# A change to a kernel

A Trainium2 kernel in raw Bass. Each change is traced through the code before it is run; then its result is given, and at the end why.

## The inputs

From the reference program:

~~~python
D_MODEL = 2048
BATCH = 1
SEQ = 256
DEPTH = 1
DEC_BATCH = 8
DEC_SEQ = 8
PAST_LEN = 2048
PAGE_SIZE = 128
HEAD_DIM = 128
N_HEADS = D_MODEL // HEAD_DIM
N_KV_HEADS = 4
GROUP = N_HEADS // N_KV_HEADS
KV_W = N_KV_HEADS * HEAD_DIM
CMP_LEN = 32
CMP_STRIDE = 16
CMP_SUB = CMP_LEN // CMP_STRIDE
CMP_HID = HEAD_DIM
SLC_LEN = 64
SLC_TOP = 16
N_LOCAL_BLOCKS = 2
WINDOW = 512
WIN_BLK = 128
SLC_Q_CHUNK = 64
CONV_DIM = D_MODEL
CONV_W = 3
D_FF = 4 * D_MODEL
N_KV_KINDS = 4
RMS_EPS = 1e-6
NEG = -1e30
SCALE = HEAD_DIM ** -0.5
W_IN_SPLITS = (N_HEADS * HEAD_DIM,) + (KV_W,) * 6 + (3 * N_HEADS,) + (CONV_DIM,) * 3 + (D_MODEL,) * 2
W_IN_COLS = sum(W_IN_SPLITS)
kernel_name = "nsa_shortconv_gated_hybrid_step"
~~~

## The kernel

This version passes the check below. Parts that the changes do not touch are left out, as marked.

~~~python
import concourse.bass as bass
from concourse import mybir
from contextlib import ExitStack
F32 = mybir.dt.float32
F32R = mybir.dt.float32r
I32 = mybir.dt.int32
ALU = mybir.AluOpType
ACT = mybir.ActivationFunctionType
AX = mybir.AxisListType
ds = bass.ds
P = 128
D = 2048
KT = D // P
NPR = 256
NB, NSTEP = 8, 8
NSM = NB * NSTEP
NT = NPR + NSM
NSEQ = 1 + NB
NH, NKV, GRP, HD = 16, 4, 4, 128
KVW = NKV * HD
PAST = 2048
PAGE = 128
NPAGE = PAST // PAGE
WIN = 512
CLEN, CSTR = 32, 16
NC_S = PAST // CSTR - 1
NC_P = NPR // CSTR - 1
# ... lines 28 to 39 left out
CH = KT // 2
POOL_STEPS = 18
CREDIT = 8
class Steps:
    def __init__(self, eng, sem, first=0):
        self.eng, self.sem, self.base, self.k, self.regs = eng, sem, first, 0, []
# ... lines 46 to 59 left out
    def leave(self, times):
        reg, per, before = self.regs.pop()
        assert self.k == per, f"{self.sem}: {self.k} steps in an iteration, {per} stated"
        self.k = before + per * times
def build_step(nc, A):
    ctx = ExitStack()
    with ctx:
        def at(name, shape, offset, dt=F32):
            return nc.alloc_sbuf_tensor_at("sb_" + name, shape, dt, offset=offset)
        def sem(name):
            return ctx.enter_context(nc.semaphore(name))
        def dram(name, shape):
            return nc.dram_tensor("scratch_" + name, shape, F32, kind="Internal").ap()
        TOK = KT * NT * 4
        A_SMALL = 16512
        A_HI = A_SMALL + 11776
        A_LO = A_HI + TOK
        A_Q = A_LO + TOK
# ... lines 78 to 84 stand in the diff
            n = 4
            for s in shape[1:]:
                n *= s
            o = used[0]
            used[0] = o + (n + 31) // 32 * 32
            assert used[0] <= A_HI
            return at(name, shape, o, dt)
        ident = small("ident", [P, P])
        ones = small("ones", [P, P])
        params = small("params", [P, 112])
# ... lines 95 to 110 stand in the diff
        act_lo = at("act_lo", [P, KT, NT], A_LO, F32R)
        z_hi = at("z_hi", [P, KT, NT], A_Q, F32R)
        z_lo = at("z_lo", [P, KT, NT], A_GA, F32R)
        hid_hi = at("hid_hi", [P, KT, NT], A_Q, F32R)
        hid_lo = at("hid_lo", [P, KT, NT], A_MX, F32R)
        qo = at("qo", [P, NH, NT], A_Q)
        kv = at("kv", [P, 24, NT], A_KV)
        ga = at("ga", [P, KT, NT], A_GA)
        mx = at("mx", [P, KT, NT], A_MX)
        x0 = at("x0", [P, KT, NT], A_KV)
        x1 = at("x1", [P, KT, NT], A_GA)
        sq = at("sq", [P, KT, NT], A_Q)
# ... lines 123 to 129 stand in the diff
        u_sb = at("u_sb", [P, 2, NT], A_CV + 2080 + 640)
        y_sb = at("y_sb", [P, 2, NT], A_CV + 2080 + 640 + 2560)
        z_sb = at("z_sb", [P, 2, NT], A_MX)
        gw_hi = at("gw_hi", [P, KT, P], A_Q, F32R)
        gw_lo = at("gw_lo", [P, KT, P], A_Q + 8192, F32R)
        gw = at("gw", [P, KT, P], A_KV)
        gT = at("gT", [48, NT], A_KV + 8192)
# ... lines 137 to 146 stand in the diff
        A_T2 = A_RING + 65536
        vc_out = at("vc_out", [NC_S, 2, P], A_T2)
        w2 = at("w2", [P, 2, P], A_T2 + 1024)
        A_P = A_RING
        w1p = at("w1p", [P, 2, 32, P], A_HI)
        w2p = at("w2p", [P, 2, P], A_HI + 32768)
        gelu_p = at("gelu_p", [P, 2, NKV, NC_P], A_HI + 33792)
        kc_p = at("kc_p", [P, NKV, NC_P], A_HI + 34304)
        vc_p = at("vc_p", [NC_P, NKV, P], A_HI + 34560)
        mask_p = at("mask_p", [P, 2, NPR], A_HI + 36608)
        mask_c = at("mask_c", [P, 2, NC_P], A_HI + 38656)
        vis = at("vis", [P, 2], A_HI + 38784)
# ... lines 159 to 212 left out
        bank = [ctx.enter_context(nc.psum_tensor(f"bank{i}", [P, 512], F32)) for i in range(8)]
        w_ada = A["w_ada"][0].rearrange("(t p) n -> p t n", p=P)
# ... lines 215 to 219 left out
        w_mlp2 = A["w_mlp2"][0].rearrange("(f t p) n -> f p t n", p=P, t=KT)
        cache = A["cache_nsa_kv"][0].rearrange("g p k h d -> g p k (h d)")
        win = A["state_win_kv"][0].rearrange("b (c p) k h d -> b p c k (h d)", p=P)
        kc_d = dram("kc", [NB, P, NKV, NC_S])
        vc_d = dram("vc", [NB, NC_S, NKV, P])
        x_d = dram("x", [P, KT, NT])
        g_d = dram("gates", [48, NSTEP, NB])
        s_rows = sem("start_rows_loaded")
        s_w1 = sem("compress_weights_loaded")
        s_const = sem("constants_made")
# ... lines 230 to 246 stand in the diff
        s_nsum = sem("square_sums_done")
        s_h = sem("operand_split_done")
        s_raw = [sem(f"weight_panel_loaded{i}") for i in range(2)]
        s_hi = sem("weight_hi_ready")
        s_lo = sem("weight_lo_ready")
        s_chunk = sem("chunk_multiplied")
        s_ev = sem("tile_taken_out")
# ... lines 254 to 264 left out
        s_xsp = sem("x_spilled")
        s_xadd = sem("x_tile_updated")
        s_xld = sem("x_back")
        s_xld1 = sem("x_back_after_attention")
        s_pool = sem("pool_chain")
# ... lines 270 to 275 stand in the diff
        s_sc = sem("scores_done")
        s_scev = sem("scores_copied")
        s_exp = sem("exps_done")
        s_pt = sem("probs_turned")
# ... lines 280 to 283 left out
        s_oev = sem("head_out_stored")
# ... lines 285 to 288 left out
        s_ktev = [sem("sample_bank_copied_act"), sem("sample_bank_copied_dve")]
        s_hidh = sem("hidden_hi_ready")
        s_ssc = sem("sample_scores_done")
        s_sev = sem("sample_scores_copied")
# ... lines 293 to 301 left out
        s_so = sem("sample_out_stored")
        s_sm = sem("sample_out_mixed")
        s_sot = sem("sample_out_turned")
        s_hid = sem("hidden_ready")
# ... lines 306 to 311 left out
        def _(sp):
            row_src = [
# ... lines 314 to 318 left out
                (rows[0:96, 1, :], A["b_ada"][0].rearrange("(t p) -> t p", p=P)),
# ... lines 320 to 323 left out
                (rows[0:32, 6, :], A["pe_cmp_k"][0]),
                (rows[0:32, 7, :], A["pe_cmp_v"][0]),
            ]
            for dst, src in row_src:
# ... lines 328 to 354 stand in the diff
                sp.wait_ge(s_lo, (2 * t if isinstance(t, int) else 2 * t[0] + 2 * t[1]) - 4 + CREDIT)
                sp.dma_start(raw[:, slot, :, :], src).then_inc(s_raw[slot], 16)
            def dense(t0, n, src):
                with sp.Fori(0, n // 4) as i:
                    for j in range(2):
                        panel((i * 4 + t0, 2 * j), src(i * 512 + 256 * j))
            with sp.Fori(0, 4) as i:
                for half in range(2):
                    for k, col in enumerate((COL_U, COL_C, COL_B)):
                        panel((i * 12 + T_CONV, 6 * half + 2 * k), w_in[:, :, ds(i * 512 + col + 256 * half, 256)])
# ... lines 365 to 371 left out
            sp.wait_ge(s_ev, T_WA + CREDIT)
            sp.dma_start(w1p[:, 0], A["w_cmp_k1"][0].rearrange("(r d) f -> d r f", d=P)).then_inc(s_w1, 16)
            sp.dma_start(w1p[:, 1], A["w_cmp_v1"][0].rearrange("(r d) f -> d r f", d=P)).then_inc(s_w1, 16)
            sp.dma_start(w2p[:, 0, :], A["w_cmp_k2"][0]).then_inc(s_w1, 16)
            sp.dma_start(w2p[:, 1, :], A["w_cmp_v2"][0]).then_inc(s_w1, 16)
            with sp.Fori(0, NKV) as h:
                for tt in range(3):
                    sp.wait_ge(s_rev, h * 6 + 2 * tt + 2 + CREDIT)
                    n = P if tt < 2 else NSM
                    kvo = A["out_kv_prompt"][0, 0, P * tt:P * tt + P] if tt < 2 else A["out_kv_sample"][0].rearrange("b s k h d -> (b s) k h d")
                    sp.dma_start(kvo[:, :, ds(h, 1), :].rearrange("t k a d -> t k (a d)"), rowsb[0:n, tt, 0:4, :]).then_inc(s_rowdma, 16)
                    if tt < 2:
                        wo = A["out_win_prompt"][0, 0, P * tt:P * tt + P]
                        sp.dma_start(wo[:, :, ds(h, 1), :].rearrange("t k a d -> t k (a d)"), rowsb[0:n, tt, 4:6, :]).then_inc(s_rowdma, 16)
                    else:
                        for b in range(NB):
# ... lines 388 to 393 stand in the diff
                sp.dma_start(krow[:, 2, :, :], win[ds(b, 1), :, :, 0, :].rearrange("a p c n -> p (a c) n")).then_inc(s_kd[2], 16)
                for c in range(4):
                    for pg in range(4):
                        page = sp.value_load(A["page_table"][ds(b, 1), 4 * c + pg:4 * c + pg + 1], min_val=0, max_val=A["cache_nsa_kv"].shape[1] - 1)
                        if pg == 0:
                            sp.wait_ge(s_ktr, b * 26 + (-14, -10, 4, 8)[c] + 2 * CREDIT)
                        sp.dma_start(krow[:, c % 2, pg, :],
                                     cache[ds(page, 1), :, 2, :].rearrange("a p n -> p (a n)")).then_inc(s_kd[c % 2], 16)
            sp.wait_ge(s_oev, 32 + CREDIT)
            sp.wait_ge(s_so, NB + CREDIT)
# ... lines 404 to 413 left out
            for tt in range(3):
# ... lines 415 to 417 left out
                else:
                    sp.dma_start(A["out_y_sample"].rearrange("b s n -> (b s) n"), y_rows[0:NSM, 0, :]).then_inc(s_out, 16)
            sp.wait_ge(s_out, 16 * 3)
            sp.wait_ge(s_rowdma, 16 * NKV * (5 + NB))
            sp.wait_ge(s_win, 16 * (NB + 2))
        @block.gpsimd
        def _(pool):
            chain = Steps(pool, s_pool)
            chain.did(pool.memset(ident[:, :], 0.0))
            pool.memset(ones[:, :], 1.0).then_inc(s_const, 1)
# ... lines 428 to 433 stand in the diff
            with pool.Fori(0, NB) as b:
                for kind in range(2):
                    for pair in range(2):
                        pool.wait_ge(s_cmp_ev, b * 4 + 2 * kind + pair + 1 + CREDIT)
                        pool.sem_inc(s_pass[2], 1)
                        if kind == 0:
                            pool.dma_start(kc_d[ds(b, 1), :, 2 * pair:2 * pair + 2, :].rearrange("a p h c -> p (a h) c"),
                                           kc_out[:, :, :]).then_inc(s_cmp_st[0], 16)
# ... lines 442 to 447 stand in the diff
            pool.dma_start(gate_s[:, :, :], g_d.rearrange("(r h) s b -> (h s) r b", r=3)).then_inc(s_gdma, 16)
            pool.wait_ge(s_ev, T_WA + CREDIT)
            m = Steps(pool, s_pool, chain.value())
            m.did(pool.memset(mask_p[:, :, :], 0.0))
# ... lines 452 to 454 left out
            for qt in range(2):
                m.did(pool.affine_select(out=mask_p[:, qt, :], in_=mask_p[:, qt, :], compare_op=ALU.is_ge, fill=NEG,
                                         base=P * qt, pattern=[[-1, NPR]], channel_multiplier=1))
                m.did(pool.affine_select(out=mask_c[:, qt, :], in_=mask_c[:, qt, :], compare_op=ALU.is_ge, fill=NEG,
                                         base=P * qt - CLEN + 1, pattern=[[-CSTR, NC_P]], channel_multiplier=1))
                m.did(pool.affine_select(out=vis[:, qt:qt + 1], in_=vis[:, qt:qt + 1], compare_op=ALU.is_ge, fill=0.0,
                                         base=P * qt - CLEN + 1, pattern=[[0, 1]], channel_multiplier=1))
            pool.wait_ge(s_oev, 32 + CREDIT)
# ... lines 463 to 475 left out
            pool.wait_ge(s_rowdma, 16 * NKV * (5 + NB))
            with pool.Fori(0, NB) as b:
                pool.wait_ge(s_spv, b * 2 + CREDIT)
                pool.sem_inc(s_pass[2], 1)
                pool.wait_ge(s_cmp_st[0], 16 * 2 * NB)
                pool.wait_ge(s_cmp_st[1], 16 * 2 * NB)
# ... lines 482 to 484 left out
                for c in range(4):
                    for pg in range(4):
                        page = pool.value_load(A["page_table"][ds(b, 1), 4 * c + pg:4 * c + pg + 1], min_val=0, max_val=A["cache_nsa_kv"].shape[1] - 1)
                        if pg == 0 and c == 2:
                            pool.wait_ge(s_spv, b * 2 + 1 + CREDIT)
                            pool.sem_inc(s_pass[2], 1)
                        pool.dma_start(vrow[:, c % 2, pg, :],
                                       cache[ds(page, 1), :, 3, :].rearrange("a p n -> p (a n)")).then_inc(s_vd[c % 2], 16)
            pool.wait_ge(s_m, 16)
            pool.dma_start(x1[:, :, :], x_d).then_inc(s_xld1, 16)
            pool.wait_ge(s_fin, 4)
            pool.dma_start(A["out_conv_prompt"][0, 0].rearrange("j (t p) -> j t p", p=P), cs_rows[0:2]).then_inc(s_win, 16)
            pool.dma_start(A["out_conv_sample"][0].rearrange("b j (t p) -> (b j) t p", p=P), cs_rows[2:18]).then_inc(s_win, 16)
        @block.scalar
# ... lines 499 to 528 stand in the diff
                nrm[0] += 1
                ready()
                for g in range(4):
                    act.activation(sq[:, 4 * g:4 * g + 4, :], x[:, 4 * g:4 * g + 4, :], ACT.Square).then_inc(s_sq, 1)
                act.wait_ge(s_nsum, 3 * n + 2)
                act.activation(rbc[:, :], rbc[:, :], ACT.Sqrt).then_inc(s_nsum, 1)
                if later:
                    for g in range(4):
                        act.wait_ge(s_zt, 4 * n + g + 1)
                        act.activation(act_hi[:, 4 * g:4 * g + 4, :], sq[:, 4 * g:4 * g + 4, :], ACT.Copy).then_inc(s_z, 1)
            norm_act(x0, lambda: act.wait_ge(s_xld, 16), True)
            def hi(i, per, t, ch):
                act.wait_ge(s_raw[(t // 2) % 2], i * (4 * per) + 16 * (t // 4 + 1))
                act.wait_ge(s_chunk, i * (2 * per) + 2 * t + ch - 3 + CREDIT)
                act.activation(w_hi[:, (2 * t + ch) % 4], raw[:, (t // 2) % 2, CH * ch:CH * ch + CH, P * (t % 2):P * (t % 2) + P],
                               ACT.Copy).then_inc(s_hi, 1)
# ... lines 545 to 564 left out
            def ev_conv(i, j):
                if j % 6 >= 4:
                    m = 2 * (j // 6) + j % 2
                    act.wait_ge(s_ev, i * 12 + T_CONV + j + 1 + CREDIT)
                    fence()
                    act.activation(z_hi[:, ds(i * 4 + m, 1), :], z_sb[:, j % 2, :].unsqueeze(1), ACT.Copy).then_inc(s_z, 1)
            dense_act(T_CONV, 48, ev_conv, per=12)
            act.wait_ge(s_cmp_st[0], 16 * 2 * NB)
            act.wait_ge(s_cmp_st[1], 16 * 2 * NB)
            def ev_to(dst, t0, func):
                def ev(i, j):
                    tile_done(i, t0 + j)
                    fence()
                    act.activation(dst[:, ds(i * 4 + j, 1), :], bank[j % 4][:, 0:NT].unsqueeze(1), func).then_inc(s_ev, 1)
# ... lines 579 to 584 left out
            act.wait_ge(s_ev, T_MA + CREDIT)
            act.activation(gw_hi[:, :, :], gw[:, :, :], ACT.Copy).then_inc(s_gate, 1)
# ... lines 587 to 589 left out
            dense_act(T_Q, 16, ev_to(qo, T_Q, ACT.Copy))
            act.wait_ge(s_gate, 7)
            act.wait_ge(s_gdma, 32)
            dense_act(T_KV, 24, ev_to(kv, T_KV, ACT.Copy), last=True)
            for kind in range(2):
                act.wait_ge(s_pe, 1 + kind)
                act.activation(gelu_p[:, kind], bank[6 + kind][:, 0:NKV * NC_P].rearrange("p (h c) -> p h c", h=NKV),
                               ACT.Gelu_apprx_tanh, bias=pe_col[:, kind:kind + 1]).then_inc(s_gelu, 1)
            with act.Fori(0, NKV) as h:
# ... lines 599 to 605 stand in the diff
                    act.activation(rowsb[0:rows_n, tt, k0:k0 + kn, :],
                                   bank[n % 2][0:rows_n, 0:kn * P].rearrange("p (k d) -> p k d", d=P), ACT.Copy).then_inc(s_rev, 1)
                act.wait_ge(s_scev, h * 10 + 10 + CREDIT)
                for u in range(8):
                    nk = P * (u % 2 + 1)
                    for br in range(2):
                        act.activation(S_p[:, u, br, 0:nk], S_p[:, u, br, 0:nk], ACT.Exp, scale=SCALE,
                                       bias=nmp[:, u, 1 + br:2 + br], accum_out=den[:, u, 1 + br:2 + br]).then_inc(s_exp, 1)
                    act.activation(S_c[:, u, :], S_c[:, u, :], ACT.Exp, scale=SCALE,
                                   bias=nmp[:, u, 0:1], accum_out=den[:, u, 0:1]).then_inc(s_exp, 1)
                for f in range(10):
                    act.wait_ge(s_pt, h * 10 + f + 1)
                    act.wait_ge(s_pv, h * 8 + (f - 3 if f >= 2 else 0) + CREDIT)
                    if f < 2:
                        act.activation(PTc[:, 4 * f:4 * f + 4, :], bank[6][0:NC_P, :].rearrange("p (u q) -> p u q", q=P),
                                       ACT.Copy).then_inc(s_ptev, 1)
                    else:
                        u = f - 2
                        tiles = (0, 2) if u % 2 == 0 else (0, 1, 2, 3)
                        if u % 2 == 0:
                            act.activation(PT[:, u % 2, 0:4:2, :], bank[f % 2][:, :].rearrange("p (k q) -> p k q", q=P)[:, 0:4:2, :],
                                           ACT.Copy).then_inc(s_ptev, 1)
                        else:
                            act.activation(PT[:, u % 2, :, :], bank[f % 2][:, :].rearrange("p (k q) -> p k q", q=P),
                                           ACT.Copy).then_inc(s_ptev, 1)
            with act.Fori(0, NB) as b:
# ... lines 632 to 634 left out
                for pc in range(5):
                    if pc == 1:
                        act.wait_ge(s_selp, b * 3 + 1)
                        act.activation(PTcs[:, :], bank[7][0:NC_S, 0:P], ACT.Copy).then_inc(s_sexp, 1)
                    for hd in range(0, NKV, 2):
                        act.wait_ge(s_ktr, b * 26 + 4 * pc + hd + 1 + 2 * CREDIT)
                        act.wait_ge(s_ssc, b * 6 + (pc if pc >= 2 else 0) + CREDIT)
                        act.activation(kT[:, pc % 2, hd, :], bank[0][:, :], ACT.Copy).then_inc(s_ktev[0], 1)
# ... lines 643 to 647 left out
                for f in range(0, 6, 2):
                    act.wait_ge(s_ktr, b * 26 + 20 + f + 1 + 2 * CREDIT)
                    act.activation(PTs[:, 4 * f:4 * f + 4, :], bank[0][:, :].rearrange("p (k q) -> p k q", q=P),
                                   ACT.Copy).then_inc(s_ktev[0], 1)
            def split_act(src, wait_for):
                wait_for()
                for g in range(4):
                    act.activation(act_hi[:, 4 * g:4 * g + 4, :], src[:, 4 * g:4 * g + 4, :], ACT.Copy).then_inc(s_z, 1)
            split_act(qo, lambda: (act.wait_ge(s_so, NB + CREDIT), act.wait_ge(s_oev, 32 + CREDIT)))
# ... lines 657 to 662 left out
            def mlp(f, last):
                def ev_hidden(i, j):
# ... lines 665 to 667 left out
                    act.activation(rl[:, j, :], bank[j][:, 0:NT], ACT.Relu).then_inc(s_ev, 1)
                    act.wait_ge(s_ev, n + T_MLP + j + 1 + CREDIT)
                    fence()
                    act.activation(hid_hi[:, ds(i * 4 + j, 1), :], rl[:, j, :].unsqueeze(1), ACT.Square).then_inc(s_hidh, 1)
# ... lines 672 to 677 left out
            for g in range(4):
                act.wait_ge(s_ftr, g + 1)
                act.activation(cs_rows[:, 4 * g:4 * g + 4, :], bank[g % 4][0:2 * NSEQ, :].rearrange("p (k q) -> p k q", q=P),
                               ACT.Copy).then_inc(s_fin, 1)
            for f in range(12):
# ... lines 683 to 687 left out
                act.activation(y_rows[0:n, tt % 2, 512 * g:512 * g + 512], bank[f % 4][0:n, :], ACT.Copy).then_inc(s_fev, 1)
        @block.tensor
        def _(pe):
            mm, tr = nc.tensor.matmul, nc.tensor.transpose
            pe.sem_inc(s_chunk, CREDIT)
            pe.sem_inc(s_kt_bank, 2 * CREDIT)
            pe.sem_inc(s_cmp_h, CREDIT)
            pe.sem_inc(s_ada_pe, CREDIT)
            pe.sem_inc(s_pv, CREDIT)
            pe.sem_inc(s_ktr, 2 * CREDIT)
            pe.sem_inc(s_ssc, CREDIT)
            pe.sem_inc(s_spv, CREDIT)
# ... lines 700 to 705 left out
            tr(bank[0][:, 320:352], rows[0:32, 7, :], ident[0:32, 0:32]).then_inc(s_tr, 1)
            for k in range(3):
                last = tr(bank[1][:, P * k:P * k + P], rows[:, 3 + k, :], ident[:, :])
            last.then_inc(s_tr, 1)
            for k in range(KT):
                if k >= 4:
                    pe.wait_ge(s_x0, k - 3)
                for tt in range(3):
                    n = P if tt < 2 else NSM
                    last = tr(bank[2 + k % 4][:, P * tt:P * tt + n], x_rows[0:n, tt, P * k:P * k + P], ident[0:n, 0:n])
                last.then_inc(s_tr, 1)
            pe.wait_ge(s_w1, 64)
            pe.wait_ge(s_prm, 8)
            for kind in range(2):
                for r in range(CLEN):
# ... lines 721 to 767 stand in the diff
                nrm[0] += 1
                for k in range(KT):
                    if k % 4 == 0:
                        pe.wait_ge(s_sq, 4 * n + k // 4 + 1)
                    last = mm(bank[7][:, 0:NT], ones[:, :], sq[:, k, :], start=(k == 0), stop=(k == KT - 1))
                last.then_inc(s_nsum, 1)
            norm_pe()
            def dense_pe(t0, n, x_hi, x_lo, per=4, outer=None, first=None):
# ... lines 776 to 778 left out
                with pe.Fori(0, times) as i:
                    for j in range(per):
                        t = t0 + j
                        step = i * per if outer is None else outer * 32 + i * 4
                        pe.wait_ge(s_ev, step + t + 1 - 4 + CREDIT)
                        for ch in range(2):
                            pe.wait_ge(s_lo, step * 2 + 2 * t + ch + 1 + CREDIT)
                            buf = (2 * t + ch) % 4
                            for k in range(CH):
                                kk = CH * ch + k
# ... lines 789 to 795 left out
            dense_pe(T_MC, 16, act_hi, act_lo, first=lambda: pe.wait_ge(s_ev, T_MC + CREDIT))
            dense_pe(T_WC, 16, z_hi, z_lo, first=lambda: (pe.wait_ge(s_ev, T_WC + CREDIT), pe.wait_ge(s_zl, 16)))
            dense_pe(T_MA, 16, act_hi, act_lo, first=lambda: pe.wait_ge(s_ev, T_MA + CREDIT))
# ... lines 799 to 808 left out
            dense_pe(T_Q, 16, act_hi, act_lo, first=lambda: pe.wait_ge(s_ev, T_Q + CREDIT))
            dense_pe(T_KV, 24, act_hi, act_lo, first=lambda: pe.wait_ge(s_ev, T_KV + CREDIT))
            pe.wait_ge(s_ev, T_WA + CREDIT)
            pe.wait_ge(s_gate, 7)
            pe.wait_ge(s_w1, 128)
            for kind in range(2):
                hout = bank[6 + kind][:, 0:NKV * NC_P].rearrange("p (h c) -> p h c", h=NKV)
# ... lines 816 to 888 left out
            with pe.Fori(0, NB) as b:
# ... lines 890 to 952 left out
                for par in range(2):
                    pe.wait_ge(s_ktev[par], b * 13 + 13 + CREDIT)
                pe.wait_ge(s_vne, b * 2 + 2)
                pe.wait_ge(s_sev, b * 5 + 5 + CREDIT)
# ... lines 957 to 974 left out
                tr(bank[6][:, 0:P], os_row[:, :], ident[:, :]).then_inc(s_sot, 1)
            pe.wait_ge(s_h, 8)
            dense_pe(T_WA, 16, act_hi, act_lo)
            dense_pe(T_WO, 16, act_hi, act_lo, first=lambda: (pe.wait_ge(s_ev, T_WO + CREDIT), pe.wait_ge(s_h, 12)))
            norm_pe()
            pe.wait_ge(s_h, 16)
            def outer_first(taken, hidden=None):
                pe.wait_ge(s_ev, taken)
                if hidden is not None:
                    pe.wait_ge(s_hid, hidden)
                pe.sem_inc(s_pass[1], 1)
# ... lines 986 to 994 left out
            for f in range(12):
                tt, g = f // 4, f % 4
                n = P if tt < 2 else NSM
# ... lines 998 to 1000 left out
                else:
                    pe.wait_ge(s_fev, f - 3)
                for k in range(4):
                    last = tr(bank[f % 4][0:n, P * k:P * k + P], sq[:, 4 * g + k, P * tt:P * tt + n], ident[:, :])
# ... lines 1005 to 1011 stand in the diff
            def seq(ins):
                step.did(ins)
                step.wait()
            dve.wait_ge(s_tr, 2)
            V.tensor_copy(params[:, :], bank[0][:, 0:112]).then_inc(s_prm, 1)
            V.tensor_copy(b_ada[:, :], bank[0][:, 128:224]).then_inc(s_prm, 1)
            V.tensor_copy(cT[:, :, 0], bank[0][:, 256:272]).then_inc(s_prm, 1)
            V.tensor_copy(peT[:, 0, :], bank[0][:, 288:320]).then_inc(s_prm, 1)
            V.tensor_copy(peT[:, 1, :], bank[0][:, 320:352]).then_inc(s_prm, 1)
            V.tensor_copy(cT[:, :, 1:NSEQ], bank[1][:, 0:P].rearrange("p (b t) -> p t b", b=NB)).then_inc(s_prm, 1)
# ... lines 1022 to 1051 stand in the diff
                n = nrm[0]
                nrm[0] += 1
                dve.wait_ge(s_nsum, 3 * n + 1)
                V.tensor_scalar(rbc[:, :], bank[7][:, 0:NT], 1.0 / D, EPS, ALU.mult, ALU.add).then_inc(s_nsum, 1)
# ... lines 1056 to 1058 left out
            def per_seq(v, k0, kn):
                return v[:, k0:k0 + kn, 1:NSEQ].unsqueeze(3).to_broadcast([P, kn, NB, NSTEP])
            def by_seq(x):
                return x.rearrange("p k (b s) -> p k b s", b=NB)
            def lo(i, per, t, ch):
                dve.wait_ge(s_hi, i * (2 * per) + 2 * t + ch + 1)
                buf = (2 * t + ch) % 4
                V.tensor_tensor(w_lo[:, buf], raw[:, (t // 2) % 2, CH * ch:CH * ch + CH, P * (t % 2):P * (t % 2) + P],
                                w_hi[:, buf].bitcast(F32), ALU.subtract).then_inc(s_lo, 1)
            def modulate(x, gain, shift, scale, z0):
# ... lines 1069 to 1071 left out
                for g in range(4):
# ... lines 1073 to 1079 left out
                    V.tensor_tensor(by_seq(sq[:, k4, NPR:NT]), by_seq(sq[:, k4, NPR:NT]), per_seq(shift, 4 * g, 4), ALU.add).then_inc(s_zt, 1)
                    dve.wait_ge(s_zt, 4 * n + g + 1)
                for g in range(4):
                    k4 = slice(4 * g, 4 * g + 4)
                    dve.wait_ge(s_z, z0 + g + 1)
                    V.tensor_tensor(act_lo[:, k4, :], sq[:, k4, :], act_hi[:, k4, :].bitcast(F32), ALU.subtract).then_inc(s_h, 1)
# ... lines 1086 to 1110 left out
            def ev_conv(i, j):
                kind, m = (j % 6) // 2, j % 2
# ... lines 1113 to 1386 left out
def kernel(**inputs):
# ... lines 1388 to 1392 left out
    arrays, A = {}, {}
    for name in _INS:
        a = _np.ascontiguousarray(inputs[name])
        arrays[f"in_{name}"] = a
        A[name] = nc.dram_tensor(f"in_{name}", a.shape, _mybir.dt.from_np(a.dtype), kind="ExternalInput").ap()
    for name, shape in _OUTS:
        A[f"out_{name}"] = nc.dram_tensor(f"res_{name}", shape, _mybir.dt.float32, kind="ExternalOutput").ap()
# ... lines 1400 to 1402 left out
~~~

## The check

Each version is built for the chip and then run in the instruction-level simulator with its race detector on. The run must end, and the outputs must be finite and agree with the reference within bounds. A version can fail by a data race, a semaphore race, a deadlock, NaN or inf, wrong values, a read of memory that it has not written, or a refusal by the build. The simulator fills memory that was never written with NaN and refuses most reads of bytes that still belong to an earlier tile.

## Change 1, to the kernel above

~~~diff
--- before.py
+++ after.py
@@ -78,7 +78,7 @@
         A_KV = A_Q + TOK
         A_GA = A_KV + 24 * NT * 4
         A_MX = A_GA + TOK
-        A_RING = A_MX + TOK
+        A_RING = A_MX + TOK + 256
         A_END = 229344
         used = [A_SMALL]
         def small(name, shape, dt=F32):
@@ -95,16 +95,20 @@
         b_ada = small("b_ada", [P, 96])
         ada = small("ada", [P, 96, NSEQ])
         cT = small("cT", [P, KT, NSEQ])
-        cs = small("cs", [P, KT, NSEQ])
+        A_CS = used[0]
+        cs = at("cs", [P, KT, 32], A_CS)
         a_mul = small("a_mul", [P, KT, NSEQ])
+        tmp_s = small("tmp_s", [P, NSM])
+        gate_p = small("gate_p", [P, 2, 48])
+        gate_s = small("gate_s", [P, 3, NB])
+        cstate = small("cstate", [P, KT, 2 * NSEQ])
+        assert used[0] >= A_CS + KT * 32 * 4
+        sel9 = small("sel9", [P, NSEQ])
+        ada_row = at("ada_row", [P, 256], used[0])
         rbc = small("rbc", [P, NT])
         pe_col = small("pe_col", [P, 2])
         peT = small("peT", [P, 2, 32])
-        tmp_s = small("tmp_s", [P, NSM])
-        gate_p = small("gate_p", [P, 2, 48])
-        gate_s = small("gate_s", [P, 3, NB])
         prevT = small("prevT", [P, 2 * NB, KT])
-        cstate = small("cstate", [P, KT, 2 * NSEQ])
         g1n, g2n, gfn, cvb = (params[:, 16 * i:16 * i + 16] for i in range(4))
         cvw = [params[:, 64 + 16 * j:80 + 16 * j] for j in range(3)]
         act_hi = at("act_hi", [P, KT, NT], A_HI, F32R)
@@ -123,7 +127,7 @@
         raw = at("raw", [P, 2, KT, 256], A_RING)
         w_hi = at("w_hi", [P, 4, CH, P], A_RING + 32768, F32R)
         w_lo = at("w_lo", [P, 4, CH, P], A_RING + 32768 + 16384, F32R)
-        ada_raw = at("ada_raw", [P, 4, KT, 256], A_RING)
+        ada_raw = at("ada_raw", [P, 2, KT, 256], A_RING + 32768)
         A_CV = A_KV + TOK
         up_p = at("up_p", [P, 2, NPR + 2], A_CV)
         up_s = at("up_s", [P, 2, NB, NSTEP + 2], A_CV + 2080)
@@ -137,10 +141,14 @@
         gTs = at("gTs", [48, NSTEP, NB], A_KV + 8192 + 1280)
         x_rows = at("x_rows", [P, 3, D], A_HI)
         rows = at("rows", [P, 8, P], A_HI + 3 * D * 4)
-        w1 = at("w1", [P, 2, 32, P], A_HI)
-        pages = at("pages", [P, 2, NPAGE, KVW], A_HI + 32768)
-        keyT = at("keyT", [P, 2, 2, PAST], A_HI + 32768 + 65536)
-        A_T = A_HI + 131072
+        w1_hi = at("w1_hi", [P, 2, 32, P], A_HI, F32R)
+        w1_lo = at("w1_lo", [P, 2, 32, P], A_HI + 32768, F32R)
+        w1 = at("w1", [P, 2, 32, P], A_HI + 65536)
+        KEYS = 2 * PAST + CSTR
+        keyT_hi = at("keyT_hi", [P, 2, KEYS], A_HI + 65536, F32R)
+        keyT_lo = at("keyT_lo", [P, 2, KEYS], A_HI + 65536 + 8 * KEYS, F32R)
+        pages = at("pages", [P, 2, NPAGE, 2 * HD], A_RING)
+        A_T = A_HI + 65536 + 16 * KEYS
         gelu = at("gelu", [P, 2 * NC_S], A_T)
         kc_out = at("kc_out", [P, 2, NC_S], A_T + 1024)
         assert A_T + 2048 <= A_RING
@@ -230,17 +238,23 @@
         s_tr = sem("start_transposes_done")
         s_prm = sem("start_rows_turned")
         s_x0 = sem("x_feature_major")
-        s_page = [sem("k_pages_loaded"), sem("v_pages_loaded")]
+        s_page = [sem("pair0_pages_loaded"), sem("pair1_pages_loaded")]
+        s_w1_hi = sem("compress_weights_hi")
+        s_w1_lo = sem("compress_weights_lo")
         s_kt_bank = sem("key_bank_filled")
-        s_kt_ev = [sem("key_bank_copied_act"), sem("key_bank_copied_dve")]
+        s_kt_hi = sem("key_bank_hi_copied")
+        s_kt_ev = sem("key_bank_split")
         s_cmp_h = sem("compress_hidden_done")
         s_gelu = sem("compress_gelu_done")
         s_cmp_o = sem("compress_out_done")
         s_cmp_ev = sem("compress_out_copied")
         s_cmp_st = [sem("kc_stored"), sem("vc_stored")]
+        s_cmp_free = [sem("kc_out_free"), sem("vc_out_free")]
         s_pe_b = sem("pe_bias_summed")
-        s_ada = [sem(f"ada_panel_loaded{i}") for i in range(4)]
+        s_ada = [sem(f"ada_panel_loaded{i}") for i in range(2)]
         s_ada_pe = sem("ada_panel_multiplied")
+        s_ada_row = sem("ada_rows_copied")
+        s_ada_t = sem("ada_rows_turned")
         s_ada_ev = sem("ada_panel_copied")
         s_silu = sem("silu_of_c_done")
         s_sq = sem("squares_done")
@@ -270,6 +284,7 @@
         s_out = sem("outputs_written")
         s_win = sem("window_rows_written")
         s_rowdma = sem("kv_rows_written")
+        s_rowfree = sem("kv_rows_free")
         s_bun = sem("head_bundle_copied")
         s_rtr = sem("kv_rows_turned")
         s_rev = sem("kv_rows_copied")
@@ -328,27 +343,23 @@
                 sp.dma_start(dst, src).then_inc(s_rows, 16)
             sp.dma_start(x_rows[:, 0:2, :], A["x_prompt"][0].rearrange("(t p) n -> p t n", p=P)).then_inc(s_rows, 16)
             sp.dma_start(x_rows[0:NSM, 2, :], A["x_sample"].rearrange("b s n -> (b s) n")).then_inc(s_rows, 16)
-            sp.wait_ge(s_x0, 16)
-            sp.dma_start(x_d, mx[:, :, :]).then_inc(s_xsp, 16)
-            sp.wait_ge(s_prm, 8)
             sp.dma_start(w1[:, 0], A["w_cmp_k1"][0].rearrange("(r d) f -> d r f", d=P)).then_inc(s_w1, 16)
             sp.dma_start(w1[:, 1], A["w_cmp_v1"][0].rearrange("(r d) f -> d r f", d=P)).then_inc(s_w1, 16)
             sp.dma_start(w2[:, 0, :], A["w_cmp_k2"][0]).then_inc(s_w1, 16)
             sp.dma_start(w2[:, 1, :], A["w_cmp_v2"][0]).then_inc(s_w1, 16)
-            sp.wait_ge(s_xsp, 16)
             with sp.Fori(0, NB) as b:
-                for kind in range(2):
+                page = [sp.value_load(A["page_table"][ds(b, 1), pg:pg + 1], min_val=0, max_val=A["cache_nsa_kv"].shape[1] - 1)
+                        for pg in range(NPAGE)]
+                for u in range(4):
+                    kind, pair = u // 2, u % 2
+                    sp.wait_ge(s_kt_bank, b * 32 + 8 * u - 8 + 2 * CREDIT)
                     for pg in range(NPAGE):
-                        page = sp.value_load(A["page_table"][ds(b, 1), pg:pg + 1], min_val=0, max_val=A["cache_nsa_kv"].shape[1] - 1)
-                        if pg == 0:
-                            sp.wait_ge(s_kt_bank, b * 32 + 16 * kind - 16 + 2 * CREDIT)
-                        sp.dma_start(pages[:, kind, pg, :],
-                                     cache[ds(page, 1), :, kind, :].rearrange("a p n -> p (a n)")).then_inc(s_page[kind], 16)
-            with sp.Fori(0, 12) as i:
-                for j in range(4):
-                    sp.wait_ge(s_ada_pe, i * 4 + j - 3 + CREDIT)
-                    sp.dma_start(ada_raw[:, j, :, :], w_ada[:, :, ds(i * 1024 + 256 * j, 256)]).then_inc(s_ada[j], 16)
-            sp.wait_ge(s_ada_ev, 48 + CREDIT)
+                        sp.dma_start(pages[:, pair, pg, :],
+                                     cache[ds(page[pg], 1), :, kind, 256 * pair:256 * pair + 256].rearrange("a p n -> p (a n)")).then_inc(s_page[pair], 16)
+                    for p in ((2 * u, 2 * u + 1) if u < 3 else ()):
+                        sp.wait_ge(s_ada_pe, b * 6 + p - 1 + CREDIT)
+                        sp.dma_start(ada_raw[:, p % 2, :, :], w_ada[:, :, ds(b * 1536 + 256 * p, 256)]).then_inc(s_ada[p % 2], 16)
+            sp.wait_ge(s_cmp_ev, 4 * NB + CREDIT)
             sp.dma_start(x0[:, :, :], x_d).then_inc(s_xld, 16)
             def panel(t, src):
                 slot = (t // 2) % 2 if isinstance(t, int) else t[1] // 2 % 2
@@ -388,6 +399,8 @@
                             wo = A["out_win_sample"][0, b, WIN - NSTEP:WIN]
                             sp.dma_start(wo[:, :, ds(h, 1), :].rearrange("t k a d -> t k (a d)"),
                                          rowsb[NSTEP * b:NSTEP * b + NSTEP, tt, 4:6, :]).then_inc(s_rowdma, 16)
+                sp.wait_ge(s_rowdma, h * (16 * (5 + NB)) + 16 * (5 + NB))
+                sp.sem_inc(s_rowfree, 1)
             sp.wait_ge(s_sel, 1)
             with sp.Fori(0, NB) as b:
                 sp.wait_ge(s_ktr, b * 26 - 6 + 2 * CREDIT)
@@ -428,6 +441,8 @@
             chain.wait()
             pool.affine_select(out=ident[:, :], in_=ident[:, :], compare_op=ALU.not_equal, fill=1.0, base=0,
                                pattern=[[-1, P]], channel_multiplier=1).then_inc(s_const, 1)
+            pool.wait_ge(s_x0, 16)
+            pool.dma_start(x_d, mx[:, :, :]).then_inc(s_xsp, 16)
             for b in range(NB):
                 pool.dma_start(A["out_win_sample"][0, b, 0:WIN - NSTEP].rearrange("t k h d -> t (k h d)"),
                                A["state_win_kv"][0, b, NSTEP:WIN].rearrange("t k h d -> t (k h d)")).then_inc(s_win, 16)
@@ -442,6 +457,8 @@
                         else:
                             pool.dma_start(vc_d[ds(b, 1), :, 2 * pair:2 * pair + 2, :].rearrange("a p h c -> p (a h) c"),
                                            vc_out[:, :, :]).then_inc(s_cmp_st[1], 16)
+                        pool.wait_ge(s_cmp_st[kind], b * 32 + 16 * pair + 16)
+                        pool.sem_inc(s_cmp_free[kind], 1)
             pool.wait_ge(s_gate, 5)
             pool.dma_start(g_d, gTs[:, :, :]).then_inc(s_gdma, 16)
             pool.wait_ge(s_gdma, 16)
@@ -499,30 +516,50 @@
         def _(act):
             fence = lambda: act.wait_ge(s_const, 1)
             act.sem_inc(s_gelu, CREDIT)
-            act.sem_inc(s_kt_ev[0], CREDIT)
+            act.sem_inc(s_cmp_o, CREDIT)
+            act.sem_inc(s_rowfree, CREDIT)
             act.sem_inc(s_rev, CREDIT)
             act.sem_inc(s_ptev, CREDIT)
             act.sem_inc(s_ktev[0], CREDIT)
             for k in range(KT):
                 act.wait_ge(s_tr, 3 + k)
                 act.activation(mx[:, k, :], bank[2 + k % 4][:, 0:NT], ACT.Copy).then_inc(s_x0, 1)
-            act.wait_ge(s_prm, 8)
-            act.activation(cs[:, :, :], cT[:, :, :], ACT.Silu).then_inc(s_silu, 1)
-            with act.Fori(0, NB) as b:
-                for kind in range(2):
-                    for pair in range(2):
-                        u = 2 * kind + pair
-                        for f in range(0, 8, 2):
-                            act.wait_ge(s_kt_bank, b * 32 + 8 * u + f + 1 + 2 * CREDIT)
-                            act.wait_ge(s_cmp_h, b * 4 + u - 1 + CREDIT)
-                            act.activation(keyT[:, pair, f // 4, 512 * (f % 4):512 * (f % 4) + 512], bank[f % 4][:, :],
-                                           ACT.Copy).then_inc(s_kt_ev[0], 1)
-                        act.wait_ge(s_cmp_h, b * 4 + u + 1 + CREDIT)
-                        act.wait_ge(s_cmp_o, b * 4 + u)
-                        if kind == 0 and pair == 0:
-                            act.wait_ge(s_pe_b, 2)
-                        act.activation(gelu[:, :], bank[4 + pair][:, 0:2 * NC_S], ACT.Gelu_apprx_tanh,
-                                       bias=pe_col[:, kind:kind + 1]).then_inc(s_gelu, 1)
+            act.wait_ge(s_prm, 10)
+            act.activation(cs[:, :, 0:NSEQ], cT[:, :, :], ACT.Silu).then_inc(s_silu, 1)
+            act.wait_ge(s_w1, 64)
+            act.wait_ge(s_tr, 18)
+            for kind in range(2):
+                act.activation(w1_hi[:, kind], w1[:, kind], ACT.Copy).then_inc(s_w1_hi, 1)
+            act.wait_ge(s_w1_lo, 2)
+            act.wait_ge(s_pe_b, 2)
+            act.wait_ge(s_xsp, 16)
+            act.activation(keyT_hi[:, :, 2 * PAST:KEYS], ident[:, 0:2 * CSTR].rearrange("p (a c) -> p a c", a=2), ACT.Copy).then_inc(s_w1_hi, 1)
+            def keys_hi(b, u, f):
+                act.wait_ge(s_kt_bank, b * 32 + 8 * u + f + 1 + 2 * CREDIT)
+                act.wait_ge(s_cmp_h, b * 4 + u - 1 + CREDIT)
+                act.activation(keyT_hi[:, u % 2, 512 * f:512 * f + 512], bank[f % 4][:, :], ACT.Copy).then_inc(s_kt_hi, 1)
+            def compress_act(b, last):
+                for u in range(4):
+                    kind, pair = u // 2, u % 2
+                    def ada_row_out(p):
+                        act.wait_ge(s_ada_pe, b * 6 + p + 1 + CREDIT)
+                        act.activation(ada_row[:, :], bank[7][:, 0:256], ACT.Copy).then_inc(s_ada_row, 1)
+                    for f in range(8):
+                        if f in (0, 4) and u < 3:
+                            ada_row_out(2 * u + f // 4)
+                        if f == 5:
+                            act.wait_ge(s_cmp_h, b * 4 + u + 1 + CREDIT)
+                            act.wait_ge(s_cmp_o, b * 4 + u + CREDIT)
+                            act.activation(gelu[:, :].rearrange("p (h c) -> p h c", h=2),
+                                           bank[4 + pair][:, 0:2 * P].rearrange("p (h c) -> p h c", h=2)[:, :, 0:NC_S], ACT.Gelu_apprx_tanh,
+                                           bias=pe_col[:, kind:kind + 1]).then_inc(s_gelu, 1)
+                        if not (last and u == 3):
+                            keys_hi(b, u + 1, f)
+            for f in range(8):
+                keys_hi(0, 0, f)
+            with act.Fori(0, NB - 1) as b:
+                compress_act(b, False)
+            compress_act(NB - 1, True)
             nrm = [0]
             def norm_act(x, ready, later):
                 n = nrm[0]
@@ -599,7 +636,7 @@
                 for n in range(6):
                     tt, kg = n // 2, n % 2
                     act.wait_ge(s_rtr, h * 6 + n + 1)
-                    act.wait_ge(s_rowdma, h * (16 * (5 + NB)))
+                    act.wait_ge(s_rowfree, h + CREDIT)
                     act.wait_ge(s_pv, h * 8 + CREDIT)
                     rows_n = P if tt < 2 else NSM
                     k0, kn = (0, 4) if kg == 0 else (4, 2)
@@ -721,47 +758,67 @@
                     last = mm(bank[7][:, kind:kind + 1], w1[:, kind, r, :], peT[:, kind, r:r + 1], start=(r == 0), stop=(r == CLEN - 1))
             last.then_inc(s_pe_b, 1)
             pe.wait_ge(s_x0, 16)
-            with pe.Fori(0, NB) as b:
-                for kind in range(2):
-                    for pair in range(2):
-                        u = 2 * kind + pair
-                        if pair == 0:
-                            pe.wait_ge(s_page[kind], b * (16 * NPAGE) + 16 * NPAGE)
-                        for f in range(8):
-                            pe.wait_ge(s_kt_ev[f % 2], b * 16 + 4 * u + f // 2 - 1 + CREDIT)
-                            c0 = P * (2 * pair + f // 4)
-                            for pg in range(4):
-                                last = tr(bank[f % 4][:, P * pg:P * pg + P], pages[:, kind, 4 * (f % 4) + pg, c0:c0 + P], ident[:, :])
-                            last.then_inc(s_kt_bank, 1)
-                        for par in range(2):
-                            pe.wait_ge(s_kt_ev[par], b * 16 + 4 * u + 4 + CREDIT)
-                        if pair == 0 and kind == 0:
-                            pass
-                        pe.wait_ge(s_gelu, b * 4 + u - 1 + CREDIT)
-                        hout = bank[4 + pair][:, 0:2 * NC_S].rearrange("p (h c) -> p h c", h=2)
-                        for r in range(CLEN):
-                            last = mm(hout, w1[:, kind, r, :], keyT[:, pair, :, r:r + CSTR * (NC_S - 1) + 1:CSTR],
-                                      start=(r == 0), stop=(r == CLEN - 1))
-                        last.then_inc(s_cmp_h, 1)
-                        pe.wait_ge(s_gelu, b * 4 + u + 1 + CREDIT)
-                        pe.wait_ge(s_cmp_ev, b * 4 + u + CREDIT)
-                        if kind == 0:
-                            last = mm(bank[6][:, 0:2 * NC_S], w2[:, 0, :], gelu[:, :], start=True, stop=True)
-                        else:
-                            for hh in range(2):
-                                last = mm(bank[6][0:NC_S, P * hh:P * hh + P], gelu[:, NC_S * hh:NC_S * hh + NC_S], w2[:, 1, :],
-                                          start=True, stop=True)
-                        last.then_inc(s_cmp_o, 1)
             pe.wait_ge(s_silu, 1)
-            with pe.Fori(0, 12) as i:
-                for j in range(4):
-                    pe.wait_ge(s_ada[j], i * 16 + 16)
-                    pe.wait_ge(s_ada_ev, i * 4 + j - 3 + CREDIT)
+            pe.wait_ge(s_pe_b, 2)
+            pe.wait_ge(s_w1_lo, 3)
+            def keys_bank(b, u, f):
+                kind, pair = u // 2, u % 2
+                if f == 0:
+                    pe.wait_ge(s_page[pair], b * (32 * NPAGE) + 16 * NPAGE * (kind + 1))
+                pe.wait_ge(s_kt_ev, b * 32 + 8 * u + f - 3 + CREDIT)
+                for pg in range(4):
+                    last = tr(bank[f % 4][:, P * pg:P * pg + P], pages[:, pair, 4 * (f % 4) + pg, P * (f // 4):P * (f // 4) + P], ident[:, :])
+                last.then_inc(s_kt_bank, 1)
+            def compress_pe(b, last_one):
+                def ada_prod(p):
+                    pe.wait_ge(s_ada[p % 2], b * 48 + 16 * (p // 2) + 16)
+                    pe.wait_ge(s_ada_ev, b * 6 + p + CREDIT)
+                    for kk in range(4):
+                        for g in range(4):
+                            last = mm(bank[7][32 * g:32 * g + 32, 0:256], cs[:, 4 * kk + g, :], ada_raw[:, p % 2, 4 * kk + g, :],
+                                      start=(kk == 0), stop=(kk == 3))
+                    last.then_inc(s_ada_pe, 1)
+                def ada_turn(p):
+                    pe.wait_ge(s_ada_row, b * 6 + p + 1)
                     for half in range(2):
-                        for k in range(KT):
-                            last = mm(bank[j][:, 16 * half:16 * half + NSEQ], ada_raw[:, j, k, P * half:P * half + P], cs[:, k, :],
-                                      start=(k == 0), stop=(k == KT - 1))
-                    last.then_inc(s_ada_pe, 1)
+                        last = mm(bank[7][:, 16 * half:16 * half + NSEQ], ada_row[:, P * half:P * half + P], sel9[:, :], start=True, stop=True)
+                    last.then_inc(s_ada_t, 1)
+                for u in range(4):
+                    kind, pair = u // 2, u % 2
+                    if u < 3:
+                        ada_prod(2 * u)
+                    pe.wait_ge(s_kt_ev, b * 32 + 8 * u + 8 + CREDIT)
+                    pe.wait_ge(s_gelu, b * 4 + u - 1 + CREDIT)
+                    hout = bank[4 + pair][:, 0:2 * P]
+                    for f in range(8):
+                        for r in range(6 * f, min(6 * f + 6, CLEN)):
+                            k_hi, k_lo = (k[:, pair, r:r + CSTR * (2 * P - 1) + 1:CSTR] for k in (keyT_hi, keyT_lo))
+                            mm(hout, w1_hi[:, kind, r, :], k_hi, start=(r == 0), stop=False)
+                            mm(hout, w1_lo[:, kind, r, :], k_hi, start=False, stop=False)
+                            last = mm(hout, w1_hi[:, kind, r, :], k_lo, start=False, stop=(r == CLEN - 1))
+                            if r == CLEN - 1:
+                                last.then_inc(s_cmp_h, 1)
+                        if not (last_one and u == 3):
+                            keys_bank(b, u + 1, f)
+                        if u < 3:
+                            if f in (1, 5):
+                                ada_turn(2 * u + f // 4)
+                            elif f == 3:
+                                ada_prod(2 * u + 1)
+                    pe.wait_ge(s_gelu, b * 4 + u + 1 + CREDIT)
+                    pe.wait_ge(s_cmp_ev, b * 4 + u + CREDIT)
+                    if kind == 0:
+                        last = mm(bank[6][:, 0:2 * NC_S], w2[:, 0, :], gelu[:, :], start=True, stop=True)
+                    else:
+                        for hh in range(2):
+                            last = mm(bank[6][0:NC_S, P * hh:P * hh + P], gelu[:, NC_S * hh:NC_S * hh + NC_S], w2[:, 1, :],
+                                      start=True, stop=True)
+                    last.then_inc(s_cmp_o, 1)
+            for f in range(8):
+                keys_bank(0, 0, f)
+            with pe.Fori(0, NB - 1) as b:
+                compress_pe(b, False)
+            compress_pe(NB - 1, True)
             nrm = [0]
             def norm_pe():
                 n = nrm[0]
@@ -1005,7 +1062,7 @@
                 last.then_inc(s_ftr, 1)
         @block.vector
         def _(dve):
-            for c in (s_kt_ev[1], s_cmp_ev, s_ada_ev, s_lo, s_ev, s_scev, s_oev, s_ktev[1], s_sev, s_so, s_hid):
+            for c in (s_kt_ev, s_cmp_free[0], s_cmp_free[1], s_cmp_ev, s_ada_ev, s_lo, s_ev, s_scev, s_oev, s_ktev[1], s_sev, s_so, s_hid):
                 dve.sem_inc(c, CREDIT)
             step = Steps(dve, s_dv)
             V = nc.vector
@@ -1022,30 +1079,46 @@
             for k in range(2):
                 V.tensor_copy(prevT[:, 8 * k:8 * k + 8, :],
                               bank[1][:, P + P * k:2 * P + P * k].rearrange("p (r t) -> p r t", r=8)).then_inc(s_prm, 1)
+            V.memset(cs[:, :, :], 0.0).then_inc(s_prm, 1)
+            V.tensor_reduce(sel9[:, :], ident[:, :].rearrange("p (g s) -> p s g", g=4)[:, 0:NSEQ, :], AX.X, ALU.add).then_inc(s_prm, 1)
             dve.wait_ge(s_pe_b, 1)
             V.tensor_copy(pe_col[:, :], bank[7][:, 0:2]).then_inc(s_pe_b, 1)
-            with dve.Fori(0, NB) as b:
-                for kind in range(2):
-                    for pair in range(2):
-                        u = 2 * kind + pair
-                        for f in range(1, 8, 2):
-                            dve.wait_ge(s_kt_bank, b * 32 + 8 * u + f + 1 + 2 * CREDIT)
-                            dve.wait_ge(s_cmp_h, b * 4 + u - 1 + CREDIT)
-                            V.tensor_copy(keyT[:, pair, f // 4, 512 * (f % 4):512 * (f % 4) + 512],
-                                          bank[f % 4][:, :]).then_inc(s_kt_ev[1], 1)
-                        dve.wait_ge(s_cmp_st[kind], b * 32 + 16 * pair)
-                        dve.wait_ge(s_cmp_o, b * 4 + u + 1)
-                        if kind == 0:
-                            V.tensor_copy(kc_out[:, :, :], bank[6][:, 0:2 * NC_S].rearrange("p (h c) -> p h c", h=2)).then_inc(s_cmp_ev, 1)
-                        else:
-                            V.tensor_copy(vc_out[:, :, :], bank[6][0:NC_S, 0:2 * P].rearrange("p (h d) -> p h d", h=2)).then_inc(s_cmp_ev, 1)
-            with dve.Fori(0, 12) as i:
-                for j in range(4):
-                    dve.wait_ge(s_ada_pe, i * 4 + j + 1 + CREDIT)
-                    V.tensor_tensor(ada[:, ds(i * 8 + 2 * j, 2), :],
-                                    bank[j][:, 0:32].rearrange("p (a c) -> p a c", a=2)[:, :, 0:NSEQ],
-                                    b_ada[:, ds(i * 8 + 2 * j, 2)].unsqueeze(2).to_broadcast([P, 2, NSEQ]), ALU.add).then_inc(s_ada_ev, 1)
+            for kind in range(2):
+                dve.wait_ge(s_w1_hi, kind + 1)
+                V.tensor_tensor(w1_lo[:, kind], w1[:, kind], w1_hi[:, kind].bitcast(F32), ALU.subtract).then_inc(s_w1_lo, 1)
+            dve.wait_ge(s_w1_hi, 3)
+            V.tensor_tensor(keyT_lo[:, :, 2 * PAST:KEYS], keyT_hi[:, :, 2 * PAST:KEYS].bitcast(F32), keyT_hi[:, :, 2 * PAST:KEYS].bitcast(F32),
+                            ALU.subtract).then_inc(s_w1_lo, 1)
+            def keys_lo(b, u, f):
+                dve.wait_ge(s_kt_hi, b * 32 + 8 * u + f + 1)
+                part = (slice(None), u % 2, slice(512 * f, 512 * f + 512))
+                V.tensor_tensor(keyT_lo[part], bank[f % 4][:, :], keyT_hi[part].bitcast(F32), ALU.subtract).then_inc(s_kt_ev, 1)
+            def compress_dve(b, last):
+                for u in range(4):
+                    kind, pair = u // 2, u % 2
+                    def ada_out(p):
+                        dve.wait_ge(s_ada_t, b * 6 + p + 1)
+                        V.tensor_tensor(ada[:, ds(b * 12 + 2 * p, 2), :],
+                                        bank[7][:, 0:32].rearrange("p (a c) -> p a c", a=2)[:, :, 0:NSEQ],
+                                        b_ada[:, ds(b * 12 + 2 * p, 2)].unsqueeze(2).to_broadcast([P, 2, NSEQ]), ALU.add).then_inc(s_ada_ev, 1)
+                    for f in range(8):
+                        if not (last and u == 3):
+                            keys_lo(b, u + 1, f)
+                        if f in (2, 5) and u < 3:
+                            ada_out(2 * u + f // 4)
+                    dve.wait_ge(s_cmp_free[kind], b * 2 + pair + CREDIT)
+                    dve.wait_ge(s_cmp_o, b * 4 + u + 1 + CREDIT)
+                    if kind == 0:
+                        V.tensor_copy(kc_out[:, :, :], bank[6][:, 0:2 * NC_S].rearrange("p (h c) -> p h c", h=2)).then_inc(s_cmp_ev, 1)
+                    else:
+                        V.tensor_copy(vc_out[:, :, :], bank[6][0:NC_S, 0:2 * P].rearrange("p (h d) -> p h d", h=2)).then_inc(s_cmp_ev, 1)
+            for f in range(8):
+                keys_lo(0, 0, f)
+            with dve.Fori(0, NB - 1) as b:
+                compress_dve(b, False)
+            compress_dve(NB - 1, True)
             dve.wait_ge(s_ada_ev, 48 + CREDIT)
+            dve.wait_ge(s_cmp_o, 4 * NB + CREDIT)
             sh1, sc1v, gt1, sh2, sc2v, gt2 = (ada[:, 16 * k:16 * k + 16, :] for k in range(6))
             nrm = [0]
             def rstd():
~~~

### Trace

1. The hunks in order.
- Layout: A_RING grows by 256. `cs` becomes [P,16,32] overlaid on a_mul..cstate. New `sel9`, and `ada_row` over rbc. `ada_raw` becomes 2 slots at A_RING+32768. `w1_hi`/`w1_lo`, `keyT_hi`/`keyT_lo` and `pages` move.
- Semaphores: s_page per pair, s_w1_hi, s_w1_lo, s_kt_hi, a single s_kt_ev, s_cmp_free, s_ada (2), s_ada_row, s_ada_t, s_rowfree.
- SP: w1 loads at once, pages per (kind, pair), ada panels interleaved, x0 load waits on s_cmp_ev, s_rowfree raised per head.
- Pool: spills mx, raises s_cmp_free.
- ACT, PE, DVE: software-pipelined compression with ada on bank 7, three-term F32R products, last trip peeled.

2. Bytes. TOK = 20480. A_HI = 28288, A_LO = 48768, A_Q = 69248, A_KV = 89728, A_GA = 120448, A_MX = 140928, A_RING = 161664. w1_hi 28288–61056, w1_lo 61056–93824, w1 93824–126592. KEYS = 4112, so keyT_hi is 93824–126720, keyT_lo 126720–159616, A_T = 159616. A_T+2048 = 161664, so the assert holds with equality. pages 161664–194432, ada_raw to 227200, vc_out and w2 to 229248, below A_END 229344. Tensors in lines 159–212 are left out, so their ends cannot be summed.

3. Small area. From A_CS: 576+256+384+96+1152 = 2464, at least 2048. ada_row's 1024 lie in rbc's 1280. The total shrinks by 576 and gains 64 for sel9. Does anything write a_mul, tmp_s, gates, cstate or rbc while cs or ada_row lives? DVE's printed start touches none, and its later code follows `dve.wait_ge(s_ada_ev, 48 + CREDIT)`. gate_s is filled by Pool after s_gate 5, in the later phase.

4. Startup overlays. w1_hi covers x_rows and rows (to 56960). ACT waits `s_tr, 18`: 2 plus 16 transposes, all readers. w1 is DMAd to fresh bytes. keyT_hi covers w1, and its first write, the tail, follows `s_w1_lo, 2` and `s_pe_b, 2`, so both the DVE and PE reads are over. keyT_lo and gelu cover mx: ACT waits `s_xsp, 16`, and DVE's first keyT_lo write follows s_w1_hi 3, raised after that. Pool's spill waits `s_x0, 16`. The bytes are safe.

5. s_prm: params, b_ada, cT, peT, peT, cT, prevT twice make 8; memset 9; sel9 10. ACT waits 10 before Silu into cs, so the zero padding lands first. ident was used by the transposes behind s_tr 2, so it exists when sel9 reads it. sel9[p,s] is 1 where p%32 = s.

6. Is the tail cycle circular? ACT raises s_w1_hi to 2; DVE makes both lows; ACT writes the tail (3); DVE subtracts the tail from itself, giving 0 (s_w1_lo 3); PE waits 3. DVE first waits s_pe_b 1, which PE meets from s_w1 64 and s_prm 8. It resolves.

7. Key indices. The slice ends at r+4080; r = 31 gives 4111, inside 4112. Head 1 starts at 2048 = 16*128, so column 128. Columns 127 and 255 are finite and dropped by `[:, :, 0:NC_S]`. All 4096 positions come from f = 0..7, with head f//4 from page columns P*(f//4).

8. Page counts. Each pair gets 16*16 = 256 per kind. b=0,u=0 waits 256; u=2 waits 512; u=4 gives kind 2, so 768, which is trip 1's first load. SP refills at count 8u−8, when unit u−2, the slot's last user, is transposed. The two fills of one semaphore are therefore never in flight together.

9. Key banks. keys_bank waits 8u+f−3, the count through f−4, the last user of bank f%4. ACT reads, raises s_kt_hi, then DVE reads the same bank, so the two never meet there. ACT's `s_cmp_h, b*4+u-1` means unit u−2's product has finished before its slot is overwritten; DVE follows ACT.

10. Trip b=0,u=0 by hand. Prologue: 8 banks go through. PE: ada_prod(0), wait s_kt_ev 8+8, products r 0–5, keys_bank(1,0); f=1 then ada_turn(0), needing ACT's row at f=0, available. f=3: ada_prod(1) waits s_ada_ev 1+8; DVE gives it after keys_lo(1,2), whose bank is already issued. ACT f=4 copies row 1 from that product. f=5: r 30,31 raise s_cmp_h, then keys_bank(1,5), then ada_turn(1). ACT's gelu at f=5 waits for s_cmp_h 1, which PE reaches after keys_bank(1,4), whose s_kt_ev bound is f=1 of unit 1. keys_bank(1,7) needs only f=4's predecessor, f=3. No cycle.

11. Tail of the trip. PE waits s_gelu 1+8, s_cmp_ev 0+8, writes bank 6. DVE waits s_cmp_free 0+8 and s_cmp_o 1+8. For b=0,u=1 free needs 9, raised by Pool after store 16. u=3, last: no keys, no ada, gelu still at f=5; DVE copies. Middle trip b=3,u=2: s_cmp_o wait for gelu is 14+8, the count of earlier outputs. It agrees.

12. Bank 7. ada_prod's groups write partitions 32g..32g+31, start at kk=0 for each g. Would interleaved starts clear one another? The Trainium skill's page on PSUM puts the zero region at bank × written quadrants, so four quadrants are independent. Different column tiles may share a bank, and start partitions 0/32/64/96 are legal. ada_turn writes after s_ada_row; DVE reads after s_ada_t; the next product waits s_ada_ev. The two halves' starts clear bits, not data. Columns 9–15 are not read.

13. ada values. The four quadrants hold the partial sums of k = 4kk+g; sel9 adds them. Tile b*12+2p+half matches column b*1536+256p+128half; 8*6 = 48 panels. Slot waits: b*48+16(p//2)+16, 3 per trip. SP's `p - 1` protects panel p−2. The next row copy follows a later PE product, and matmuls complete in program order.

14. Does SP block PE? Order is pages u, panels 2u, 2u+1, pages u+1. Panel 2u+1 needs product 2u−1, made in unit u−1; PE needs panel 2u before keys_bank(u+1). Fine.

15. Banks 4/5: `s_gelu b*4+u-1` covers unit u−2. First use follows `s_x0, 16`; banks 0/1 follow s_prm 8.

16. Exit. SP waits s_cmp_ev 32+8, after every PE read of keyT, w1 and pages; x0 then overwrites. x_d's write is behind ACT's s_xsp wait, ordered through the chain. DVE adds `s_cmp_o, 4*NB + CREDIT` before reusing up_p's bytes, which lie in keyT_hi. ACT's later work starts at s_xld.

17. s_rowfree: per head 4+1+8 = 13 DMAs, 208 counts; SP waits the full total and ACT waits h+8. Each added credit has one raiser, and the first counted raise of s_cmp_o depends on ACT's gelu, behind its credit.

18. SP now holds 16 page registers at once, against 32 loads per trip before. The Trainium skill does not state a limit.

19. Nothing found fails. The riskiest new access is keyT_hi/keyT_lo over w1 and mx, closed by `act.wait_ge(s_xsp, 16)` with `s_w1_lo, 2`. Residual doubt: unseen tensors past the shifted A_RING and the register count. The forecast is a pass.

Verdict before the run: it passes the check (chance of passing: 85 in 100).

### Result

The version passed the check.

## Why change 1 passed

A near version failed with a data race:

~~~text
PsumBankConflict: PSUM bank conflict (core 0): PE WRITE(bank0) and the earlier Activation READ(bank0) both use PSUM bank 0, partitions 0-31, and nothing orders them: the earlier instruction is Activation instruction #20 and engine PE is only synchronized with Activation instructions through #17.
Prior Instruction I-2297 : ACT Activation wait:S[x_spilled]>=16 out=[dt.float32r@sb_keyT_hi_99_set+4096:[[8224, 128], [4112, 2], [1, 16]]] in=[dt.float32@bank0_set:[[512, 128], [1, 32]], 0, 1, 0] func=ActivationFunctionType.Copy  update:S[compress_weights_hi]++1
[cut]
~~~

From that version to this one (the hunks that bear on the fault; 5 others are left out):

~~~diff
--- before.py
+++ after.py
@@ -534,6 +534,10 @@
             act.wait_ge(s_pe_b, 2)
             act.wait_ge(s_xsp, 16)
-            act.activation(keyT_hi[:, :, 2 * PAST:KEYS], bank[0][:, 0:2 * CSTR].rearrange("p (a c) -> p a c", a=2), ACT.Copy).then_inc(s_w1_hi, 1)
-            with act.Fori(0, NB) as b:
+            act.activation(keyT_hi[:, :, 2 * PAST:KEYS], ident[:, 0:2 * CSTR].rearrange("p (a c) -> p a c", a=2), ACT.Copy).then_inc(s_w1_hi, 1)
+            def keys_hi(b, u, f):
+                act.wait_ge(s_kt_bank, b * 32 + 8 * u + f + 1 + 2 * CREDIT)
+                act.wait_ge(s_cmp_h, b * 4 + u - 1 + CREDIT)
+                act.activation(keyT_hi[:, u % 2, 512 * f:512 * f + 512], bank[f % 4][:, :], ACT.Copy).then_inc(s_kt_hi, 1)
+            def compress_act(b, last):
                 for u in range(4):
                     kind, pair = u // 2, u % 2
@@ -755,5 +761,14 @@
             pe.wait_ge(s_silu, 1)
             pe.wait_ge(s_pe_b, 2)
-            with pe.Fori(0, NB) as b:
+            pe.wait_ge(s_w1_lo, 3)
+            def keys_bank(b, u, f):
+                kind, pair = u // 2, u % 2
+                if f == 0:
+                    pe.wait_ge(s_page[pair], b * (32 * NPAGE) + 16 * NPAGE * (kind + 1))
+                pe.wait_ge(s_kt_ev, b * 32 + 8 * u + f - 3 + CREDIT)
+                for pg in range(4):
+                    last = tr(bank[f % 4][:, P * pg:P * pg + P], pages[:, pair, 4 * (f % 4) + pg, P * (f // 4):P * (f // 4) + P], ident[:, :])
+                last.then_inc(s_kt_bank, 1)
+            def compress_pe(b, last_one):
                 def ada_prod(p):
                     pe.wait_ge(s_ada[p % 2], b * 48 + 16 * (p // 2) + 16)
@@ -773,26 +788,22 @@
                     if u < 3:
                         ada_prod(2 * u)
-                    pe.wait_ge(s_page[pair], b * (32 * NPAGE) + 16 * NPAGE * (kind + 1))
-                    for f in range(8):
-                        pe.wait_ge(s_kt_ev, b * 32 + 8 * u + f - 3 + CREDIT)
-                        for pg in range(4):
-                            last = tr(bank[f % 4][:, P * pg:P * pg + P], pages[:, pair, 4 * (f % 4) + pg, P * (f // 4):P * (f // 4) + P], ident[:, :])
-                        last.then_inc(s_kt_bank, 1)
-                        if f == 3 and u < 3:
-                            ada_turn(2 * u)
-                    if u < 3:
-                        ada_prod(2 * u + 1)
                     pe.wait_ge(s_kt_ev, b * 32 + 8 * u + 8 + CREDIT)
                     pe.wait_ge(s_gelu, b * 4 + u - 1 + CREDIT)
-                    pe.wait_ge(s_w1_lo, 3)
                     hout = bank[4 + pair][:, 0:2 * P]
-                    for r in range(CLEN):
-                        k_hi, k_lo = (k[:, pair, r:r + CSTR * (2 * P - 1) + 1:CSTR] for k in (keyT_hi, keyT_lo))
-                        mm(hout, w1_hi[:, kind, r, :], k_hi, start=(r == 0), stop=False)
-                        mm(hout, w1_lo[:, kind, r, :], k_hi, start=False, stop=False)
-                        last = mm(hout, w1_hi[:, kind, r, :], k_lo, start=False, stop=(r == CLEN - 1))
-                    last.then_inc(s_cmp_h, 1)
-                    if u < 3:
-                        ada_turn(2 * u + 1)
+                    for f in range(8):
+                        for r in range(6 * f, min(6 * f + 6, CLEN)):
+                            k_hi, k_lo = (k[:, pair, r:r + CSTR * (2 * P - 1) + 1:CSTR] for k in (keyT_hi, keyT_lo))
+                            mm(hout, w1_hi[:, kind, r, :], k_hi, start=(r == 0), stop=False)
+                            mm(hout, w1_lo[:, kind, r, :], k_hi, start=False, stop=False)
+                            last = mm(hout, w1_hi[:, kind, r, :], k_lo, start=False, stop=(r == CLEN - 1))
+                            if r == CLEN - 1:
+                                last.then_inc(s_cmp_h, 1)
+                        if not (last_one and u == 3):
+                            keys_bank(b, u + 1, f)
+                        if u < 3:
+                            if f in (1, 5):
+                                ada_turn(2 * u + f // 4)
+                            elif f == 3:
+                                ada_prod(2 * u + 1)
                     pe.wait_ge(s_gelu, b * 4 + u + 1 + CREDIT)
                     pe.wait_ge(s_cmp_ev, b * 4 + u + CREDIT)
~~~

The easiest place to break is the first write of PSUM bank 0 by PE in `keys_bank(0, 0, 0)`, beside ACT's setup of the `keyT_hi` tail.

In the near version the tail copy read `bank[0][:, 0:2 * CSTR]`. PE had waited for `s_silu` and `s_pe_b` but met `pe.wait_ge(s_w1_lo, 3)` only before the products, after the transposes into bank 0. The first such transpose waits `s_kt_ev` 5, which the credit of 8 already meets. ACT's order is 16 copies, Silu (17), two `w1_hi` copies (18, 19) and the tail (20). That fits the message: instruction #20 unordered, PE synchronized "only … through #17". The PE write is likely that transpose; its instruction is cut from the message.

The passing version removes the pair twice over. The tail reads `ident[:, 0:2 * CSTR]`, so it no longer touches PSUM. `pe.wait_ge(s_w1_lo, 3)` also stands ahead of `keys_bank`, and count 3 comes from DVE after `s_w1_hi` 3, the tail's own increment. Either edit alone orders or removes the access (neither alone was run).

The rule is in the message, and the PSUM skill page states it too: two engines on one bank and quadrant need ordering. The near version's effect on a chip was not run.

The trace in hindsight. Step 6 (PE "waits 3") and step 15 (earlier readers of banks 0 and 1) hold what decides the case. The trace never tied that wait to bank 0, nor remarked that the tail's source is `ident` rather than a bank. Its named riskiest access, the overlay on w1 and mx, is a real one and is closed, but it is not where the near version broke.

Step 10 is false in "`s_kt_ev` bound is f=1 of unit 1": `keys_bank(1,4)` waits 8+4−3 = 9 beyond the credit, which is all of unit 0 plus f=0 of unit 1. The absence of a cycle stands. Step 17's split "4+1+8" groups by tile what can also be grouped by output: per head the printed SP loop issues three `out_kv` DMAs, two prompt window DMAs and eight sample window DMAs. Its totals of 13 and 208 stand.

The pass settles, for the checker, the open doubts on the 16 page registers and on tensors in left-out lines; steps 2 and 18 had left these open.

To carry over. When a setup copy on one engine reads a PSUM bank that a pipelined loop on PE will write, check that PE's wait covering that copy stands before the first write of the bank, not merely before the products that use the copied data.
